# Expert-output gating moved to the PSUM evacuation on the Vector engine, with the shared expert folded into X early

A Trainium2 kernel in raw Bass, reviewed for correctness before it was run.

## The reference

~~~python
import math
import jax, jax.numpy as jnp
from jax import lax
import numpy as np
D_MODEL = 1024
BATCH = 1
SEQ = 256
DEPTH = 1
CHUNK = 64
D_MIX = D_MODEL
D_CONV = D_MIX // 2
CONV_K = 3
D_SSM = D_MIX - D_CONV
SSM_HEADDIM = 64
SSM_HEADS = D_SSM // SSM_HEADDIM
SSM_GROUPS = 2
SSM_STATE = 128
SSM_CONV_K = 4
D_XBC = D_SSM + 2 * SSM_GROUPS * SSM_STATE
D_IN_PROJ = 3 * D_CONV + D_SSM + D_XBC + SSM_HEADS
N_EXPERTS = 64
TOP_K = 8
N_EXPERT_GROUPS = 8
TOPK_GROUPS = 4
D_EXPERT = 256
D_SHARED = 256
ROUTED_SCALE = 2.5
EPS = 1e-6
kernel_name = "hybrid_conv_ssd_moe_adaln_block"
def rms_norm(x, g):
    xf = x.astype(jnp.float32)
    y = xf * lax.rsqrt(jnp.mean(xf * xf, axis=-1, keepdims=True) + EPS)
    return (y * g.astype(jnp.float32)).astype(x.dtype)
def modulate(h, shift, scale):
    return h * (1 + scale[:, None, :]) + shift[:, None, :]
def causal_dwconv(u, w):
    k, ch = w.shape
    return lax.conv_general_dilated(
        u, w[:, None, :].astype(u.dtype), window_strides=(1,), padding=[(k - 1, 0)],
        dimension_numbers=("NWC", "WIO", "NWC"), feature_group_count=ch)
def segsum(a):
    cs = jnp.cumsum(a, axis=-1)
    n = a.shape[-1]
    diff = cs[..., :, None] - cs[..., None, :]
    return jnp.where(jnp.tril(jnp.ones((n, n), dtype=bool)), diff, -jnp.inf)
def ssd_chunked(xh, dt, A, Bm, Cm):
    b, s, h, p = xh.shape
    g, n = Bm.shape[-2:]
    r = h // g
    nc = s // CHUNK
    x = xh.reshape(b, nc, CHUNK, g, r, p)
    dtc = dt.reshape(b, nc, CHUNK, g, r)
    Bc = Bm.reshape(b, nc, CHUNK, g, n)
    Cc = Cm.reshape(b, nc, CHUNK, g, n)
    a = jnp.moveaxis(dtc * A.reshape(g, r), 2, -1)
    a_cs = jnp.cumsum(a, axis=-1)
    dtx = x * dtc[..., None]
    cb = jnp.einsum("bclgn,bcsgn->bcgls", Cc, Bc)
    wts = cb[:, :, :, None] * jnp.exp(segsum(a))
    y_diag = jnp.einsum("bcgrls,bcsgrp->bclgrp", wts, dtx)
    decay_l = jnp.moveaxis(jnp.exp(a_cs[..., -1:] - a_cs), -1, 2)
    states = jnp.einsum("bclgn,bclgrp->bcgrpn", Bc, dtx * decay_l[..., None])
    chunk_decay = jnp.exp(a_cs[..., -1])
    def step(prev, inp):
        st, dec = inp
        return prev * dec[..., None, None] + st, prev
    init = jnp.zeros((b, g, r, p, n), jnp.float32)
    _, prev_states = lax.scan(step, init, (jnp.moveaxis(states, 1, 0), jnp.moveaxis(chunk_decay, 1, 0)))
    prev_states = jnp.moveaxis(prev_states, 0, 1)
    out_decay = jnp.moveaxis(jnp.exp(a_cs), -1, 2)
    y_off = jnp.einsum("bclgn,bcgrpn->bclgrp", Cc, prev_states) * out_decay[..., None]
    return (y_diag + y_off).reshape(b, s, h, p)
def short_conv_mixer(gate_b, gate_c, u, w):
    return gate_b * causal_dwconv(gate_c * u, w)
def ssd_mixer(z, xbc, dt_raw, conv_w, conv_b, dt_bias, a_log, d_skip, norm_g):
    b, s, _ = z.shape
    xbc = jax.nn.silu(causal_dwconv(xbc, conv_w) + conv_b.astype(xbc.dtype))
    gn = SSM_GROUPS * SSM_STATE
    xs, Bm, Cm = jnp.split(xbc.astype(jnp.float32), [D_SSM, D_SSM + gn], axis=-1)
    dt = jax.nn.softplus(dt_raw.astype(jnp.float32) + dt_bias.astype(jnp.float32))
    A = -jnp.exp(a_log.astype(jnp.float32))
    xh = xs.reshape(b, s, SSM_HEADS, SSM_HEADDIM)
    y = ssd_chunked(xh, dt, A, Bm.reshape(b, s, SSM_GROUPS, SSM_STATE), Cm.reshape(b, s, SSM_GROUPS, SSM_STATE))
    y = y + d_skip.astype(jnp.float32)[:, None] * xh
    y = y.reshape(b, s, D_SSM) * jax.nn.silu(z.astype(jnp.float32))
    return rms_norm(y, norm_g).astype(z.dtype)
def moe_ffn(h, w_router, router_bias, we_gate, we_up, we_down, ws_gate, ws_up, ws_down):
    b, s, d = h.shape
    t = h.reshape(b * s, d)
    scores = jax.nn.sigmoid(jnp.dot(t.astype(jnp.float32), w_router.astype(jnp.float32)))
    sel = scores + router_bias.astype(jnp.float32)
    grp = sel.reshape(-1, N_EXPERT_GROUPS, N_EXPERTS // N_EXPERT_GROUPS)
    grp_score = jnp.sum(lax.top_k(grp, 2)[0], axis=-1)
    _, grp_idx = lax.top_k(grp_score, TOPK_GROUPS)
    grp_mask = jnp.any(grp_idx[..., None] == jnp.arange(N_EXPERT_GROUPS), axis=-2)
    exp_mask = jnp.repeat(grp_mask, N_EXPERTS // N_EXPERT_GROUPS, axis=-1)
    _, idx = lax.top_k(jnp.where(exp_mask, sel, -jnp.inf), TOP_K)
    w = jnp.take_along_axis(scores, idx, axis=-1)
    w = w / jnp.sum(w, axis=-1, keepdims=True) * ROUTED_SCALE
    gates = jnp.sum(jax.nn.one_hot(idx, N_EXPERTS, dtype=jnp.float32) * w[..., None], axis=1).astype(t.dtype)
    out = (jax.nn.silu(t @ ws_gate) * (t @ ws_up)) @ ws_down
    for e in range(N_EXPERTS):
        hid = jax.nn.silu(t @ we_gate[e]) * (t @ we_up[e])
        out = out + gates[:, e:e + 1] * (hid @ we_down[e])
    return out.reshape(b, s, d)
def setup_inputs(seed: int = 0) -> dict:
    key = jax.random.key(seed)
    ks = iter(jax.random.split(key, 32))
    L = DEPTH
    def nrm(shape, scale):
        return jax.random.normal(next(ks), shape, jnp.float32) * scale
    x = nrm((BATCH, SEQ, D_MODEL), 1.0)
    c = nrm((BATCH, D_MODEL), 1.0)
    w_ada = nrm((L, D_MODEL, 6 * D_MODEL), 0.5 * D_MODEL ** -0.5)
    b_ada = nrm((L, 6 * D_MODEL), 0.02)
    norm_mix_g = 1.0 + nrm((L, D_MODEL), 0.02)
    w_in = nrm((L, D_MODEL, D_IN_PROJ), D_MODEL ** -0.5)
    conv_a_w = nrm((L, CONV_K, D_CONV), CONV_K ** -0.5)
    ssm_conv_w = nrm((L, SSM_CONV_K, D_XBC), SSM_CONV_K ** -0.5)
    ssm_conv_b = nrm((L, D_XBC), 0.02)
    dt0 = jnp.exp(jax.random.uniform(next(ks), (L, SSM_HEADS), jnp.float32, math.log(1e-3), math.log(1e-1)))
    ssm_dt_bias = dt0 + jnp.log(-jnp.expm1(-dt0))
    ssm_a_log = jnp.log(jax.random.uniform(next(ks), (L, SSM_HEADS), jnp.float32, 1.0, 16.0))
    ssm_d = 1.0 + nrm((L, SSM_HEADS), 0.1)
    ssm_norm_g = 1.0 + nrm((L, D_SSM), 0.02)
    w_out = nrm((L, D_MIX, D_MODEL), D_MIX ** -0.5)
    norm_ffn_g = 1.0 + nrm((L, D_MODEL), 0.02)
    w_router = nrm((L, D_MODEL, N_EXPERTS), D_MODEL ** -0.5)
    router_bias = nrm((L, N_EXPERTS), 0.01)
    we_gate = nrm((L, N_EXPERTS, D_MODEL, D_EXPERT), D_MODEL ** -0.5)
    we_up = nrm((L, N_EXPERTS, D_MODEL, D_EXPERT), D_MODEL ** -0.5)
    we_down = nrm((L, N_EXPERTS, D_EXPERT, D_MODEL), D_EXPERT ** -0.5)
    ws_gate = nrm((L, D_MODEL, D_SHARED), D_MODEL ** -0.5)
    ws_up = nrm((L, D_MODEL, D_SHARED), D_MODEL ** -0.5)
    ws_down = nrm((L, D_SHARED, D_MODEL), D_SHARED ** -0.5)
    norm_final_g = 1.0 + nrm((D_MODEL,), 0.02)
    return {"x": x, "c": c, "w_ada": w_ada, "b_ada": b_ada, "norm_mix_g": norm_mix_g,
            "w_in": w_in, "conv_a_w": conv_a_w, "ssm_conv_w": ssm_conv_w, "ssm_conv_b": ssm_conv_b,
            "ssm_dt_bias": ssm_dt_bias, "ssm_a_log": ssm_a_log, "ssm_d": ssm_d, "ssm_norm_g": ssm_norm_g,
            "w_out": w_out, "norm_ffn_g": norm_ffn_g, "w_router": w_router, "router_bias": router_bias,
            "we_gate": we_gate, "we_up": we_up, "we_down": we_down,
            "ws_gate": ws_gate, "ws_up": ws_up, "ws_down": ws_down, "norm_final_g": norm_final_g}
def reference(x, c, w_ada, b_ada, norm_mix_g, w_in, conv_a_w, ssm_conv_w, ssm_conv_b,
              ssm_dt_bias, ssm_a_log, ssm_d, ssm_norm_g, w_out, norm_ffn_g, w_router, router_bias,
              we_gate, we_up, we_down, ws_gate, ws_up, ws_down, norm_final_g):
    gn = SSM_GROUPS * SSM_STATE
    cuts = [D_CONV, 2 * D_CONV, 3 * D_CONV, 3 * D_CONV + D_SSM, 3 * D_CONV + D_SSM + D_XBC]
    for l in range(DEPTH):
        mod = (jnp.dot(c.astype(jnp.float32), w_ada[l].astype(jnp.float32)) + b_ada[l].astype(jnp.float32)).astype(x.dtype)
        sh1, sc1, g1, sh2, sc2, g2 = jnp.split(mod, 6, axis=-1)
        h = modulate(rms_norm(x, norm_mix_g[l]), sh1, sc1)
        proj = h @ w_in[l]
        cb, cc, cu, z, xbc, dt_raw = jnp.split(proj, cuts, axis=-1)
        y_a = short_conv_mixer(cb, cc, cu, conv_a_w[l])
        y_b = ssd_mixer(z, xbc, dt_raw, ssm_conv_w[l], ssm_conv_b[l], ssm_dt_bias[l],
                        ssm_a_log[l], ssm_d[l], ssm_norm_g[l])
        x = x + g1[:, None, :] * (jnp.concatenate([y_a, y_b], axis=-1) @ w_out[l])
        h = modulate(rms_norm(x, norm_ffn_g[l]), sh2, sc2)
        x = x + g2[:, None, :] * moe_ffn(h, w_router[l], router_bias[l], we_gate[l], we_up[l], we_down[l],
                                         ws_gate[l], ws_up[l], ws_down[l])
    return rms_norm(x, norm_final_g)
_drawn_inputs = setup_inputs
def setup_inputs(seed=0):
    import zlib
    import numpy as np
    out = dict(_drawn_inputs(seed))
    spreads = {}
    factors = {}
    for name, (base, spread) in spreads.items():
        noise = np.random.default_rng([zlib.crc32(name.encode()), seed]).standard_normal(out[name].shape)
        drawn = base * np.exp(spread * noise) if base else spread * noise
        out[name] = __import__('jax').numpy.asarray(drawn.astype(out[name].dtype))
    for name, factor in factors.items():
        out[name] = (out[name] * factor).astype(out[name].dtype)
    return out
~~~

## The kernel before

This version passed the check below.

Parts that the change does not touch are left out, as marked.

~~~python
from contextlib import ExitStack
import concourse.bass as bass
from concourse import mybir
P = 128
F32 = mybir.dt.float32
BF16 = mybir.dt.bfloat16
U32 = mybir.dt.uint32
ALU = mybir.AluOpType
ACT = mybir.ActivationFunctionType
AX = mybir.AxisListType
D = 1024
KD = D // P
TT = 2
TOK = TT * P
DC = 512
DS = 512
NH = 8
HD = 64
NG = 2
HPG = NH // NG
CBLK = DC // P
XB = (DS + 2 * NG * P) // P
CK = 3
SK = 4
EPS = 1e-6
NE = 64
TOPK = 8
NGR = 8
TOPG = 4
FE = 256
FT = FE // P
ROUTED_SCALE = 2.5
NSLOT = 5
PIECE = 768
LASTP = 776
SLOTW = KD * LASTP
GU = 2 * KD * FE
FIXED = 2
WIDE, MIXED, NARROW, PAIR = "wide", "mixed", "narrow", "pair"
UNITS = [[PAIR, NARROW, MIXED],
# ... lines 41 to 54 left out
KIND = [kind for unit in UNITS for kind in unit]
NPOS = len(KIND)
UNIT_OF = [i for i, unit in enumerate(UNITS) for _ in unit]
FIRST_POS = [UNIT_OF.index(i) for i in range(len(UNITS))]
ROWS = {WIDE: [128], MIXED: [96, 32], NARROW: [64], PAIR: [32, 32]}
EXPERTS = []
# ... lines 61 to 64 left out
PROC = [q for qs in EXPERTS for q in qs]
POS_OF = [p for q in range(NE) for p in range(NPOS) if q in EXPERTS[p]]
SLOT, USE = [2, 0, 1, 4, 3], [1] * NSLOT
# ... lines 68 to 70 left out
ROWS_OF = [ROWS[KIND[p]][EXPERTS[p].index(q)] for q, p in enumerate(POS_OF)]
N_ROWS = {rows: ROWS_OF[FIXED:].count(rows) for rows in (128, 96, 64, 32)}
N_OVER = {rows: sum(n for more, n in N_ROWS.items() if more > rows) for rows in N_ROWS}
RANK = [N_OVER[ROWS_OF[q]] + ROWS_OF[FIXED:q].count(ROWS_OF[q]) for q in range(FIXED, NE)]
MAXE = max(len([q for p in range(NPOS) if UNIT_OF[p] == i for q in EXPERTS[p]]) for i in range(len(UNITS)))
NCOL = 4
SLOT_COL = 256
PICK_COL = 320
BIG = 100000.0
R_CA, R_CS, R_CB, R_NG, R_NM = 0, CK * CBLK, CK * CBLK + SK * XB, CK * CBLK + SK * XB + XB, 56
R_BA = R_NM + KD
R_END = R_BA + 2 * KD
A, I, O, S = "ada", "in", "out", "shared"
LOADS = [(A, 0, 0), (A, 1, 1), (A, 2, 2), (I, 3, 3), (I, 2, 0), (A, 3, 1), (A, 4, 2), (I, 1, 1), (A, 5, 2),
         (I, 0, 3), (A, 6, 2), (O, 0, 0), (O, 1, 1), (A, 7, 2), (S, 0, 3), (A, 8, 2)]
ADA_COLS = 2 * D
ADA_K = [(0, 3), (3, 6), (6, 8)]
OUT_K = [(0, 6), (6, 8)]
OUT_ORDER = [4, 5, 6, 7, 2, 3, 0, 1]
ORDER = [21, 22, 23, 18, 19, 20, 16, 17, 12, 13, 14, 15, 8, 9, 10, 11, 6, 7, 4, 5, 2, 3, 0, 1]
CONVS = [5, 6, 7, 2, 3, 4, 0, 1]
LATE = 384
NQ = len(ORDER)
QB = 5
# ... lines 95 to 100 left out
def build(nc, x, c, w_ada, b_ada, norm_mix_g, w_in, conv_a_w, ssm_conv_w, ssm_conv_b, ssm_dt_bias,
          ssm_a_log, ssm_d, ssm_norm_g, w_out, norm_ffn_g, w_router, router_bias, we_gate, we_up,
          we_down, ws_gate, ws_up, ws_down, norm_final_g, out):
    with ExitStack() as ctx:
        def sb(name, shape, dt=F32):
            return ctx.enter_context(nc.sbuf_tensor(name, shape, dt))
        def sem(name):
            return ctx.enter_context(nc.semaphore(name))
        ring = sb("ring", [P, NSLOT - 1, SLOTW])
        X = sb("X", [P, TT, D])
        hT_at = nc.sbuf_base
        hT = sb("hT", [P, KD, TOK])
        MOD = sb("MOD", [P, 6 * D])
# ... lines 114 to 126 left out
        WR = sb("WR", [P, KD, NE])
        slotsp = WR[:, 0:4, :].rearrange("p (s k) n -> p s (k n)", s=2)
        slotsm = WR[:, 4:8, :].rearrange("p (s k) n -> p s (k n)", s=2)
        COL = sb("COL", [P, R_END])
# ... lines 131 to 141 left out
        RT = sb("RT", [P, TT, NE, NCOL], BF16)
# ... lines 143 to 158 left out
        PS = ctx.enter_context(nc.psum_tensor("PS", [P, 8, 512], F32))
# ... lines 160 to 164 left out
        XP = XPf.rearrange("p (b n) -> p b n", b=XB)
        CU = XPf[:, 0:CBLK * TOK].rearrange("p (b n) -> p b n", b=CBLK)
        CB = XPf[:, CBLK * TOK:2 * CBLK * TOK].rearrange("p (b n) -> p b n", b=CBLK)
        XC = part(XB * TOK).rearrange("p (b n) -> p b n", b=XB)
        SZ = part(CBLK * TOK).rearrange("p (b n) -> p b n", b=CBLK)
        CC = part(CBLK * 258).rearrange("p (b n) -> p b n", b=CBLK)
        DTX = part(TT * DS).rearrange("p (t n) -> p t n", t=TT)
        prm = DTX[0:R_END, 0, 0:P]
        Ef = part(3 * NH * P)
        E = Ef.rearrange("p (h v n) -> p v h n", v=3, h=NH)
        YC = part(KD * TOK).rearrange("p (b n) -> p b n", b=KD)
        CBT = part(3 * NG * P).rearrange("p (v g n) -> p v g n", v=3, g=NG)
        XN = YC.rearrange("p b n -> p (b n)").rearrange("p (t n) -> p t n", t=TT)
        T1 = Ef[:, 0:2 * D].rearrange("p (t n) -> p t n", t=TT)
        SQ = Ef[:, 0:CBLK * TOK].rearrange("p (b n) -> p b n", b=CBLK)
        RSB = Ef[:, CBLK * TOK:CBLK * TOK + 2 * TOK].rearrange("p (b n) -> p b n", b=2)
        AB = MOD[:, 0:TT * NH * P].rearrange("p (t h n) -> p t h n", t=TT, h=NH)
# ... lines 182 to 184 left out
        o[0] = 2 * TT * D
        SG = part(2 * FE).rearrange("p (b n) -> p b n", b=2)
        HID = part(2 * FE).rearrange("p (b n) -> p b n", b=2)
        HTT = part(2 * FE).rearrange("p (b n) -> p b n", b=2)
        y_at = arena_at + 4 * o[0]
        o[0] += 2 * D
        XTf = part(2 * KD * 256)
        XT = XTf.rearrange("p (b k n) -> p b k n", b=2, k=KD)
        scratch_at = o[0]
        H2P = arena[:, 0:2 * D].rearrange("p (t n) -> p t n", t=TT)
        SH = XTf[:, 0:TT * D].rearrange("p (t n) -> p t n", t=TT)
        Y = nc.alloc_sbuf_tensor_at("Y", [P, D], F32, offset=y_at)
        G = nc.alloc_sbuf_tensor_at("G", [P, 2, TT, 256], F32, offset=gffn_at)
        mod4_at = hT_at + 4 * (KD * TOK + 4 * D)
        SCAT = nc.alloc_sbuf_tensor_at("SCAT", [P, 2, TOK], F32, offset=mod4_at)
        onehot = nc.alloc_sbuf_tensor_at("onehot", [P, TT, MAXE, P], BF16, offset=arena_at + 4 * scratch_at)
        ring4 = nc.alloc_sbuf_tensor_at("ring4", [P, GU + FT * D], F32, offset=hT_at)
        o[0] = scratch_at
        W64 = TT * NE
        score = part(W64).rearrange("p (t e) -> p t e", t=TT)
        sel = part(W64).rearrange("p (t e) -> p t e", t=TT)
        msel = part(W64).rearrange("p (t e) -> p t e", t=TT)
        maskf = part(W64).rearrange("p (t e) -> p t e", t=TT)
        gates = part(W64).rearrange("p (t e) -> p t e", t=TT)
        top8 = part(TT * NGR * 8).rearrange("p (t g j) -> p t g j", t=TT, g=NGR)
# ... lines 210 to 293 left out
        shT_ready = sem("shT_ready")
        sy_ps = sem("sy_ps")
        sh_ready = sem("sh_ready")
        cur_copied = sem("cur_copied")
# ... lines 298 to 305 left out
        order_ps = sem("order_ps")
        order_ready = sem("order_ready")
        xT_ps = sem("xT_ps")
        xT_act = sem("xT_act")
        xT_dve = sem("xT_dve")
        gu_done = sem("gu_done")
        sg_ready = sem("sg_ready")
        hid_ready = sem("hid_ready")
        hidT_ps = sem("hidT_ps")
        hidT_ready = sem("hidT_ready")
        down_ps = sem("down_ps")
        y_ready = sem("y_ready")
        scat_ready = sem("scat_ready")
        summed = sem("summed")
        more_cap = sem("more_cap")
        more_cap_ps = sem("more_cap_ps")
        more_loaded = sem("more_loaded")
        more_onehot = sem("more_onehot")
        more_slot_ps = sem("more_slot_ps")
        more_slot = sem("more_slot")
        more_xT_ps = sem("more_xT_ps")
        more_xT = sem("more_xT")
        more_gu = sem("more_gu")
        more_sg = sem("more_sg")
        more_hid = sem("more_hid")
        more_hidT_ps = sem("more_hidT_ps")
        more_hidT = sem("more_hidT")
        more_down_ps = sem("more_down_ps")
        more_y = sem("more_y")
        more_scat = sem("more_scat")
        more_done = sem("more_done")
        fin_ss = sem("fin_ss")
        fin_ms = sem("fin_ms")
        fin_std = sem("fin_std")
# ... lines 340 to 344 left out
        block = ctx.enter_context(nc.Block())
        def bank(b):
            return PS[:, b, :]
        def ada_w(n):
# ... lines 349 to 358 left out
        def gu_cols(w, k, c=None):
            cols = w[:, :, k, :].rearrange("p a (n c) -> p a c n", c=FT)
            return cols if c is None else cols[:, :, c, :]
        def parts_before(p):
            return sum(2 if kind in (WIDE, MIXED) else 1 for kind in KIND[:p])
        def unit_cols(i):
# ... lines 365 to 385 left out
        def of_unit(i):
            return [q for p in range(FIRST_POS[i], FIRST_POS[i] + len(UNITS[i])) for q in EXPERTS[p]]
        def halves(p):
            return 2 if KIND[p] in (WIDE, MIXED) else 1
        def y_part(y, p, h):
            c0 = 512 * (halves(p) - 1 - h)
            return y[:, c0:c0 + 512]
        @block.sync
        def _(sp):
# ... lines 395 to 443 left out
            for q in range(FIXED, NE):
# ... lines 445 to 456 left out
                if before is not None:
                    if q - 1 >= NSLOT:
                        sp.wait_ge(down_ps, parts_before(POS_OF[PROC[q - 1 - NSLOT]] + 1))
                    elif SLOT[q - 1] == slot_of(load_no(S, 0)):
                        sp.wait_ge(sy_ps, TT)
                    load_down(SLOT[q - 1], we_down[0, before], down_loaded[SLOT[q - 1]])
                before = e
            sp.wait_ge(down_ps, parts_before(POS_OF[PROC[NE - 1 - NSLOT]] + 1))
            load_down(SLOT[NE - 1], we_down[0, before], down_loaded[SLOT[NE - 1]])
            sp.wait_ge(order_ready, 2)
# ... lines 467 to 480 left out
        def _(pool):
# ... lines 482 to 487 left out
            pool.affine_select(out=ident[:], in_=ident[:], compare_op=ALU.not_equal, fill=1.0, base=0,
                               pattern=[[-1, P]], channel_multiplier=1).then_inc(ident_ready, 1)
            pool.memset(MOD[:, 2 * D:6 * D], 0.0).then_inc(mod_zero, 1)
            link(pool.memset(ones[:], 1.0))
            link(pool.affine_select(out=tri[:], in_=ones[:], compare_op=ALU.is_ge, fill=0.0, base=0,
# ... lines 493 to 550 left out
        def _(act):
# ... lines 552 to 566 left out
            for t in range(TT):
                act.activation(XN[:, t, :], X[:, t, :], ACT.Square, accum_out=small[:, t:t + 1]).then_inc(ss_ready, 1)
            act.wait_ge(ms_ready, 1)
            act.activation(small[:, 4:6], small[:, 2:4], ACT.Sqrt).then_inc(std_ready, 1)
            act.wait_ge(rstd_ready, 1)
            act.wait_ge(ss_ready, TT)
            for t in range(TT):
                act.activation(XN[:, t, :], X[:, t, :], ACT.Copy, scale=small[:, 6 + t:7 + t]).then_inc(xn_ready, 1)
            act.dma_start(hrow[:, 0, :], ssm_dt_bias[0].partition_broadcast(P)).then_inc(hrow_in, 16)
            act.dma_start(hrow[:, 1, :], ssm_a_log[0].partition_broadcast(P)).then_inc(hrow_in, 16)
            act.wait_ge(prm_ps, 1)
            act.copy(COL[:], PS[:, 7, 0:R_END]).then_inc(col_ready, 1)
            act.wait_ge(xnT_ps, 1)
            for b in range(4):
                act.copy(hT[:, 2 * b:2 * b + 2, :].rearrange("p k n -> p (k n)"), bank(2 + b)).then_inc(xnT_ready, 1)
            act.wait_ge(mod_zero, 1)
            act.dma_start(MOD[0:1, 2 * D:6 * D], b_ada[0:1, 2 * D:6 * D]).then_inc(bada_in, 16)
            act.wait_ge(ab1_ready, 1)
            act.wait_ge(xnT_ready, 4)
# ... lines 586 to 609 left out
            for q, m in enumerate(ORDER):
# ... lines 611 to 614 left out
                if m >= 16:
                    act.copy(XP[:, m - 16, SK - 1:SK - 1 + TOK], src).then_inc(proj_evac, 1)
                elif m >= 12:
                    act.activation(SZ[:, m - 12, :], src, ACT.Silu).then_inc(proj_evac, 1)
                elif m >= 8:
                    act.copy(CU[:, m - 8, :], src).then_inc(proj_evac, 1)
                elif m >= 4:
                    act.copy(CC[:, m - 4, CK - 1:CK - 1 + TOK], src).then_inc(proj_evac, 1)
                else:
                    act.copy(CB[:, m, :], src).then_inc(proj_evac, 1)
                if q == 11:
                    for b in CONVS:
# ... lines 627 to 631 left out
                if q == 22:
                    act.wait_ge(yms_ready, 1)
                    act.activation(RSB[:, 0, :], RSB[:, 0, :], ACT.Sqrt).then_inc(ystd_ready, 1)
            def copy_mod_rows(rows):
                for r in rows:
                    act.wait_ge(modrow_ps, r + 1)
                    act.copy(MOD[:, 2 * D + 512 * r:2 * D + 512 * r + 512],
                             bank(r % 2)).then_inc(modrow_ready, 1)
            copy_mod_rows(range(6))
            def shared_silu(t):
                act.wait_ge(sgu_ps, t + 1)
                act.activation(SG[:, t, :], PS[:, 6 - 2 * t, 0:FE], ACT.Silu).then_inc(ssg_ready, 1)
            for t in range(TT):
                act.wait_ge(x2_ready, 2 * t + 2)
                act.activation(DTX[:, 0:2, :].rearrange("p t n -> p (t n)"), X[:, t, :], ACT.Square,
                               accum_out=small[:, t:t + 1]).then_inc(ss_ready, 1)
                act.wait_ge(ms_ready, t + 2)
                act.activation(small[:, 4 + t:5 + t], small[:, 2 + t:3 + t], ACT.Sqrt).then_inc(std_ready, 1)
                if t == 1:
                    copy_mod_rows(range(6, 8))
                act.wait_ge(h2_ready, t + 1)
                act.wait_ge(h2T_ps, t + 1)
                act.copy(hT[:, 0:4, t * P:(t + 1) * P], PS[:, 2 + 2 * t, :].rearrange("p (k n) -> p k n", k=4))
                act.copy(hT[:, 4:8, t * P:(t + 1) * P],
                         PS[:, 3 + 2 * t, :].rearrange("p (k n) -> p k n", k=4)).then_inc(h2T_ready, 1)
            act.wait_ge(logit_ps, TT)
# ... lines 658 to 660 left out
            def shared_hT(t):
                act.wait_ge(shT_ps, t + 1)
                act.copy(HTT[:, t, :], PS[:, 5, 0:FE]).then_inc(shT_ready, 1)
            shared_hT(0)
            shared_silu(1)
            shared_hT(1)
            def copy_xT(i, pairs):
                for j in pairs:
                    if j % 2 == 0:
                        _, w = unit_cols(i)
                        act.wait_ge(xT_ps, 4 * i + j + 1)
                        act.copy(XT[:, i % 2, 2 * j:2 * j + 2, 0:w],
                                 bank(xt_bank(4 * i + j)).rearrange("p (k n) -> p k n", k=2)[:, :, 0:w]).then_inc(xT_act, 1)
            def silu_gate(p):
                w = FE // 2 * halves(p)
                act.wait_ge(gu_done, p + 1)
                if p:
                    act.wait_ge(hid_ready, p)
                act.activation(SG[:, p % 2, 0:w], PS[:, 6, 0:w], ACT.Silu).then_inc(sg_ready, 1)
            def copy_hidT(p):
                w = FE // 2 * halves(p)
                act.wait_ge(hidT_ps, p + 1)
                act.copy(HTT[:, p % 2, 0:w], PS[:, 7, 0:w]).then_inc(hidT_ready, 1)
            def y_copy(p, h):
                act.wait_ge(down_ps, parts_before(p) + h + 1)
                act.copy(y_part(Y, p, h), bank(5)).then_inc(y_ready, 1)
            copy_xT(0, range(4))
            silu_gate(0)
            copy_hidT(0)
            for p in range(NPOS):
                if p + 1 < NPOS:
                    silu_gate(p + 1)
                else:
                    act.activation(small[:, 15:16], ident[:, 0:1], ACT.Sqrt)
                for pairs in gather_steps(p):
                    copy_xT(UNIT_OF[p] + 1, pairs)
                y_copy(p, 0)
                if p + 1 < NPOS:
                    copy_hidT(p + 1)
                if halves(p) == 2:
                    y_copy(p, 1)
            over = act.value_load(oflag[0:1, 0:1], min_val=0, max_val=1)
            with act.If(over > 0):
                for r in range(2):
                    with act.Fori(0, NE) as e:
                        for half in range(2):
                            act.wait_ge(more_xT_ps, e * 2 + (2 * NE * r + half + 1))
                            act.copy(XTf[:, 512 * half:512 * half + 512], bank(4)).then_inc(more_xT, 1)
                        act.wait_ge(more_gu, e + (NE * r + 1))
                        act.activation(SG[:, 0, :], PS[:, 6, 0:FE], ACT.Silu).then_inc(more_sg, 1)
                        act.wait_ge(more_hidT_ps, e + (NE * r + 1))
                        act.copy(HTT[:, 0, :], PS[:, 7, 0:FE]).then_inc(more_hidT, 1)
                        for half in range(2):
                            act.wait_ge(more_down_ps, e * 2 + (2 * NE * r + half + 1))
                            act.copy(Y[:, 512 * half:512 * half + 512], bank(5)).then_inc(more_y, 1)
            with act.Else():
                act.nop()
            for t in range(TT):
                act.wait_ge(fin_ss, t + 1)
                act.activation(SH[:, t, :], X[:, t, :], ACT.Square, accum_out=small[:, t:t + 1]).then_inc(ss_ready, 1)
                act.wait_ge(fin_ms, t + 1)
                act.activation(small[:, 4 + t:5 + t], small[:, 2 + t:3 + t], ACT.Sqrt).then_inc(fin_std, 1)
        @block.vector
        def _(dve):
            counts = {}
            def signal(ins, s):
                ins.then_inc(s, 1)
                counts[id(s)] = counts.get(id(s), 0) + 1
                return counts[id(s)]
            def link(ins, s=None):
                s = dve_step if s is None else s
                dve.wait_ge(s, signal(ins, s))
            def ada(j):
# ... lines 734 to 736 left out
                dve.wait_ge(loaded[slot_of(n)], loaded_count(n))
                dst = MOD[:, ADA_COLS * (j // 3):ADA_COLS * (j // 3) + ADA_COLS]
                for k in range(k0, k1):
                    ins = dve.scalar_tensor_tensor(out=dst, in0=w[:, k - k0, :], scalar=ccol[:, k:k + 1], in1=dst,
                                                   op0=ALU.mult, op1=ALU.add)
                    link(ins, ada_acc if k == k1 - 1 else None)
            dve.wait_ge(ss_ready, TT)
            link(dve.tensor_scalar(small[:, 2:4], small[:, 0:2], 1.0 / D, EPS, ALU.mult, ALU.add), ms_ready)
            dve.wait_ge(std_ready, 1)
            link(dve.reciprocal(small[:, 6:8], small[:, 4:6]), rstd_ready)
            dve.wait_ge(ada_used, 3)
            dve.tensor_copy(mod1, bank(1)).then_inc(mod1_ready, 1)
            dve.wait_ge(modcol_ps, 1)
            dve.wait_ge(col_ready, 1)
# ... lines 751 to 759 left out
            dve.wait_ge(consts, 1)
            link(dve.tensor_reduce(lastcols[:], ident[:].rearrange("p (g n) -> p n g", g=4)[:, 32 - NH:32, :], AX.X,
                                   ALU.add))
            dve.wait_ge(dtrow_ps, 1)
# ... lines 764 to 886 left out
            ada(8)
            dve.wait_ge(modrow_ready, 2)
            for t in range(TT):
                for h in range(2):
# ... lines 891 to 896 left out
                if t == 0:
                    dve.wait_ge(gains_in, 16 * 3)
                    dve.wait_ge(modrow_ready, 6)
                    link(dve.scalar_tensor_tensor(out=MOD[:, 4 * D:5 * D], in0=MOD[:, 4 * D:5 * D], scalar=1.0, in1=gffn[:],
                                                  op0=ALU.add, op1=ALU.mult))
# ... lines 902 to 958 left out
            def decode(i):
# ... lines 960 to 962 left out
                ps = PS[:, 7, SLOT_COL:SLOT_COL + n * NCOL].rearrange("p (e c) -> p e c", e=n)
                dve.tensor_scalar(tokf[:, cols], ps[:, :, 0], float(TOK), None, ALU.add).then_inc(slot_ready, 1)
                dve.tensor_reduce(gate[:, cols], ps[:, :, 1:4], AX.X, ALU.add).then_inc(slot_ready, 1)
            def sort_experts():
                ncol, kcol, rank, more, cap = (keycol[0:NE, i:i + 1] for i in range(5))
# ... lines 968 to 996 left out
            def copy_xT(i, pairs):
                for j in pairs:
                    if j % 2 == 1:
                        _, w = unit_cols(i)
                        dve.wait_ge(xT_ps, 4 * i + j + 1)
                        dve.tensor_copy(XT[:, i % 2, 2 * j:2 * j + 2, 0:w],
                                        bank(xt_bank(4 * i + j)).rearrange("p (k n) -> p k n", k=2)[:, :, 0:w]
                                        ).then_inc(xT_dve, 1)
            def hidden(p):
                w = FE // 2 * halves(p)
                dve.wait_ge(sg_ready, p + 1)
                dve.scalar_tensor_tensor(out=HID[:, p % 2, 0:w], in0=SG[:, p % 2, 0:w], scalar=gate[:, p:p + 1],
                                         in1=PS[:, 6, w:2 * w], op0=ALU.mult, op1=ALU.mult).then_inc(hid_ready, 1)
            def scatter_matrix(p):
                if p >= 2:
                    dve.wait_ge(summed, p - 1)
                dve.tensor_scalar(SCAT[:, p % 2, :], tokrow, tokf[:, p:p + 1], None,
                                  ALU.is_equal).then_inc(scat_ready, 1)
            sort_experts()
            shared_hidden(1)
            gather_matrix(0)
            overflow_flag()
            link(dve.tensor_tensor(gates, score, maskf, ALU.mult))
            link(dve.tensor_reduce(grank[:, :, 0:1], gates, AX.X, ALU.add))
            link(dve.reciprocal(grank[:, :, 0:1], grank[:, :, 0:1]))
            for t in range(TT):
                link(dve.tensor_scalar(gates[:, t, :], gates[:, t, :], grank[:, t, 0:1], ROUTED_SCALE,
                                       ALU.mult, ALU.mult))
            for part_no in range(3):
                rt = RT[:, :, :, 1 + part_no]
                link(dve.tensor_copy(rt, gates), rt_ready)
# ... lines 1028 to 1037 left out
            for p in range(NPOS):
                i, place = UNIT_OF[p], p - FIRST_POS[UNIT_OF[p]]
                if place == 0:
                    dve.wait_ge(slot_ready, 2 * (i + 1))
                if p + 1 < NPOS:
                    if UNIT_OF[p + 1] > i:
                        dve.wait_ge(slot_ready, 2 * (i + 2))
                    hidden(p + 1)
                if place == 0 and i + 1 < len(UNITS):
                    decode(i + 1)
                for part_no, pairs in enumerate(gather_steps(p)):
                    copy_xT(i + 1, pairs)
                    if part_no == 0:
                        scatter_matrix(p)
                if place == 1 and i + 2 < len(UNITS):
                    gather_matrix(i + 2)
                    one_hots(i + 2)
            over = dve.value_load(oflag[0:1, 0:1], min_val=0, max_val=1)
            with dve.If(over > 0):
                dve.wait_ge(summed, NPOS)
                dve.tensor_copy(capb[0:NE, :], keycol[0:NE, 4:5].to_broadcast([NE, P])).then_inc(more_cap, 1)
                dve.wait_ge(more_cap_ps, 1)
                for t in range(TT):
                    dve.tensor_tensor(rankm[:, t, :], rankm[:, t, :], PS[:, 7, 0:NE], ALU.subtract).then_inc(more_cap, 1)
                dve.wait_ge(more_cap, 1 + TT)
                dve.memset(small[:, 13:14], 0.0).then_inc(more_done, 1)
                for r in range(2):
                    if r:
                        dve.tensor_scalar(rankm[:], rankm[:], float(-P), None, ALU.add).then_inc(more_cap, 1)
                        dve.wait_ge(more_cap, 2 + TT)
                    with dve.Fori(0, NE) as e:
# ... lines 1069 to 1072 left out
                                              ALU.is_equal).then_inc(more_onehot, 1)
                        dve.tensor_copy(rtcur[:, :, 0:1, :], RT[:, :, bass.ds(e, 1), :]).then_inc(more_onehot, 1)
                        dve.wait_ge(more_slot_ps, e + (NE * r + 1))
                        dve.tensor_scalar(tokf[:, 0:1], PS[:, 7, 0:1], float(TOK), None, ALU.add).then_inc(more_slot, 1)
                        dve.tensor_reduce(gate[:, 0:1], PS[:, 7, 1:4], AX.X, ALU.add).then_inc(more_slot, 1)
                        dve.wait_ge(more_slot, e * 2 + (2 * NE * r + 2))
                        dve.tensor_scalar(SCAT[:, 0, :], tokrow, tokf[:, 0:1], None,
                                          ALU.is_equal).then_inc(more_scat, 1)
                        dve.wait_ge(more_sg, e + (NE * r + 1))
                        dve.scalar_tensor_tensor(out=HID[:, 0, :], in0=SG[:, 0, :], scalar=gate[:, 0:1],
                                                 in1=PS[:, 6, FE:2 * FE], op0=ALU.mult,
                                                 op1=ALU.mult).then_inc(more_hid, 1)
                        dve.wait_ge(more_done, e + (NE * r + 2))
            with dve.Else():
                dve.nop()
            dve.wait_ge(summed, NPOS)
            dve.wait_ge(modrow_ready, 8)
            for t in range(TT):
                link(dve.tensor_tensor(SH[:, t, :].rearrange("p (a n) -> p a n", a=2), PS[:, 2 * t:2 * t + 2, :],
                                       MOD[:, 5 * D:6 * D].rearrange("p (a n) -> p a n", a=2), ALU.mult))
                link(dve.tensor_tensor(X[:, t, :], X[:, t, :], SH[:, t, :], ALU.add), fin_ss)
            for t in range(TT):
                dve.wait_ge(ss_ready, 2 * TT + t + 1)
                link(dve.tensor_scalar(small[:, 2 + t:3 + t], small[:, t:t + 1], 1.0 / D, EPS, ALU.mult, ALU.add),
                     fin_ms)
                dve.wait_ge(fin_std, t + 1)
                link(dve.reciprocal(small[:, 8 + t:9 + t], small[:, 4 + t:5 + t]))
                link(dve.scalar_tensor_tensor(out=X[:, t, :], in0=X[:, t, :], scalar=small[:, 8 + t:9 + t],
                                              in1=gfin[:], op0=ALU.mult, op1=ALU.mult), out_ready)
        @block.tensor
        def _(pe):
            pe.wait_ge(ident_ready, 1)
            pe.wait_ge(params_in, 16 * 6)
            pe.transpose(PS[:, 7, 0:R_END], prm, ident[0:R_END, 0:R_END]).then_inc(prm_ps, 1)
            def ada_rows(part_no):
                n = load_no(A, part_no)
# ... lines 1109 to 1119 left out
            for k in range(KD):
                for t in range(TT):
                    m = pe.transpose(PS[:, 2 + k // 2, (k % 2) * TOK + t * P:(k % 2) * TOK + t * P + P],
                                     XN[:, t, k * P:(k + 1) * P], ident[:])
            m.then_inc(xnT_ps, 1)
            ada_rows(2)
            pe.wait_ge(mod1_ready, 1)
            for q in range(4):
                m = pe.matmul(PS[:, 0, q:2 * KD:4], mod1[:, q * P:(q + 1) * P], ident[:, 0:P:32], start=True, stop=True)
            m.then_inc(modcol_ps, 1)
            n3 = load_no(I, 3)
# ... lines 1131 to 1221 left out
            def mod_rows(r):
                c0 = 2 * D + 512 * r
                pe.wait_ge(ada_acc, 3 * (r // 4 + 1))
                if r >= 2:
                    pe.wait_ge(modrow_ready, r - 1)
                pe.matmul(bank(r % 2), ones[:], MOD[:, c0:c0 + 512], start=True, stop=True).then_inc(modrow_ps, 1)
            pe.wait_ge(y_used, CBLK)
            for r in range(4):
# ... lines 1230 to 1277 left out
            def shared_down(t):
                pe.wait_ge(shT_ready, t + 1)
                w = down_w(slot_of(ns))
                for h in range(2):
                    for cc in range(FT):
                        m = pe.matmul(bank(2 * t + h), HTT[:, t, cc * P:(cc + 1) * P], w[:, cc, 512 * h:512 * h + 512],
                                      start=(cc == 0), stop=(cc == FT - 1))
                m.then_inc(sy_ps, 1)
            def slot_values(i):
                pe.wait_ge(onehot_ready, 2 * sum(len(of_unit(j)) for j in range(i + 1)))
# ... lines 1288 to 1345 left out
            def hidden_transposes(p):
                pe.wait_ge(hid_ready, p + 1)
                for cc in range(halves(p)):
                    m = pe.transpose(PS[:, 7, cc * P:(cc + 1) * P], HID[:, p % 2, cc * P:(cc + 1) * P], ident[:])
                m.then_inc(hidT_ps, 1)
            def down(p, half):
                if half == 0:
                    pe.wait_ge(hidT_ready, p + 1)
                    for q in EXPERTS[p]:
                        pe.wait_ge(down_loaded[SLOT[q]], 16 * USE[q])
                pe.wait_ge(y_ready, parts_before(p) + half)
                w = [down_w(SLOT[q]) for q in EXPERTS[p]]
                for cc in range(FT):
                    if KIND[p] == WIDE:
                        m = pe.matmul(bank(5), HTT[:, p % 2, cc * P:(cc + 1) * P],
                                      w[0][:, cc, 512 * half:512 * half + 512], start=(cc == 0), stop=(cc == FT - 1))
                    elif KIND[p] == MIXED:
                        for r0, r1, u in ((0, 32, 0), (32, 64, 0), (64, 96, 0), (96, 128, 1)):
                            m = pe.matmul(PS[r0:r1, 5, :], HTT[:, p % 2, cc * P + r0:cc * P + r1],
                                          w[u][:, cc, 512 * half:512 * half + 512], start=(cc == 0),
                                          stop=(cc == FT - 1))
                    elif KIND[p] == NARROW:
                        for c in range(2):
                            m = pe.matmul(PS[64 * c:64 * c + 64, 5, :], HTT[:, p % 2, 64 * cc:64 * cc + 64],
                                          w[0][:, cc, 512 * c:512 * c + 512], start=(cc == 0), stop=(cc == FT - 1))
                    else:
                        for g in range(4):
                            c, sub = g // 2, g % 2
                            m = pe.matmul(PS[32 * g:32 * g + 32, 5, :],
                                          HTT[:, p % 2, 64 * cc + 32 * sub:64 * cc + 32 * sub + 32],
                                          w[sub][:, cc, 512 * c:512 * c + 512], start=(cc == 0), stop=(cc == FT - 1))
                m.then_inc(down_ps, 1)
            def add_up(p):
                pe.wait_ge(y_ready, parts_before(p + 1))
                pe.wait_ge(scat_ready, p + 1)
                for t in range(TT):
                    for c in range(2):
                        if halves(p) == 2:
                            m = pe.matmul(bank(2 * t + c), SCAT[:, p % 2, t * P:(t + 1) * P], y_part(Y, p, c),
                                          start=False, stop=True, skip_group_check=True)
                        else:
                            m = pe.matmul(bank(2 * t + c), SCAT[64 * c:64 * c + 64, p % 2, t * P:(t + 1) * P],
                                          Y[64 * c:64 * c + 64, 0:512], start=False, stop=True,
                                          skip_group_check=True)
                m.then_inc(summed, 1)
            h2_transposes(0)
            for r in range(6, 8):
                mod_rows(r)
            pe.wait_ge(gains_in, 16 * 3)
            logits(0)
            pe.wait_ge(loaded[slot_of(ns)], loaded_count(ns))
            shared_gate_up(0, range(0, 1))
            h2_transposes(1)
            shared_gate_up(0, range(1, 2))
            logits(1)
# ... lines 1401 to 1404 left out
            pe.matmul(PS[:, 7, 0:NE], trib[:], maskb[:, 0, :], start=True, stop=True)
            pe.matmul(PS[:, 7, NE:2 * NE], trib[:], maskb[:, 1, :], start=True, stop=False)
            pe.matmul(PS[:, 7, NE:2 * NE], onesb[:], maskb[:, 0, :], start=False, stop=True)
            pe.matmul(PS[:, 7, 2 * NE:3 * NE], onesb[:], maskb[:, 0, :], start=True, stop=False)
            pe.matmul(PS[:, 7, 2 * NE:3 * NE], onesb[:], maskb[:, 1, :], start=False, stop=True)
            pe.matmul(PS[0:NE, 7, 3 * NE:3 * NE + 2], maskb[:, 0, :], onesb[:, 0:2], start=True, stop=False)
            pe.matmul(PS[0:NE, 7, 3 * NE:3 * NE + 2], maskb[:, 1, :], onesb[:, 0:2], start=False,
                      stop=True).then_inc(rank_ps, 1)
            shared_gate_up(1, range(1, 2))
# ... lines 1414 to 1417 left out
            shared_hidden_transposes(0)
            pe.wait_ge(modrow_ready, 8)
            shared_down(0)
            shared_hidden_transposes(1)
# ... lines 1422 to 1460 left out
            with pe.If(over > 0):
                pe.wait_ge(more_cap, 1)
                pe.matmul(PS[:, 7, 0:NE], capb[0:NE, :], ident[0:NE, 0:NE], start=True, stop=True).then_inc(more_cap_ps, 1)
                for r in range(2):
                    with pe.Fori(0, NE) as e:
# ... lines 1466 to 1490 left out
                        for half in range(2):
                            if half:
                                pe.wait_ge(more_y, e * 2 + (2 * NE * r + 1))
                            for cc in range(FT):
                                m = pe.matmul(bank(5), HTT[:, 0, cc * P:(cc + 1) * P],
                                              down_w(0)[:, cc, 512 * half:512 * half + 512], start=(cc == 0),
                                              stop=(cc == FT - 1))
                            m.then_inc(more_down_ps, 1)
                        pe.wait_ge(more_y, e * 2 + (2 * NE * r + 2))
                        pe.wait_ge(more_scat, e + (NE * r + 1))
                        for t in range(TT):
# ... lines 1502 to 1508 left out
_INS = ["x", "c", "w_ada", "b_ada", "norm_mix_g", "w_in", "conv_a_w", "ssm_conv_w", "ssm_conv_b", "ssm_dt_bias",
        "ssm_a_log", "ssm_d", "ssm_norm_g", "w_out", "norm_ffn_g", "w_router", "router_bias", "we_gate", "we_up",
        "we_down", "ws_gate", "ws_up", "ws_down", "norm_final_g"]
_OUTS = [((1, 256, 1024), "float32")]
def kernel(**inputs):
# ... lines 1514 to 1519 left out
    for name in _INS:
        a = _np.ascontiguousarray(inputs[name])
        arrays[f"in_{name}_dram"] = a
        args.append(nc.dram_tensor(f"in_{name}_dram", a.shape, _mybir.dt.from_np(a.dtype), kind="ExternalInput").ap())
    for i, (shape, dtype) in enumerate(_OUTS):
        dt = _mybir.dt.from_np(_np.dtype(dtype))
        args.append(nc.dram_tensor(f"out_{i}_dram", shape, dt, kind="ExternalOutput").ap())
# ... lines 1527 to 1530 left out
~~~

## The change

The change takes the evacuation of the down-projection results away from the Scalar engine and does it on the Vector engine, multiplying by the second adaLN gate during the copy. A packed gate row, `gpair`, serves the positions whose two column halves sit on separate partition halves. The shared expert's output is gated and added to `X` during the first position, so banks 0-3 restart with `start=(p == 0)`. Only one add from PSUM into `X` per token tile then remains at the tail, and the Sqrt warm-up moves to after the overflow branch.

~~~diff
--- before.py
+++ after.py
@@ -193,8 +193,9 @@
         scratch_at = o[0]
         H2P = arena[:, 0:2 * D].rearrange("p (t n) -> p t n", t=TT)
         SH = XTf[:, 0:TT * D].rearrange("p (t n) -> p t n", t=TT)
         Y = nc.alloc_sbuf_tensor_at("Y", [P, D], F32, offset=y_at)
+        gpair = nc.alloc_sbuf_tensor_at("gpair", [P, 512], F32, offset=y_at + 4 * D)
         G = nc.alloc_sbuf_tensor_at("G", [P, 2, TT, 256], F32, offset=gffn_at)
         mod4_at = hT_at + 4 * (KD * TOK + 4 * D)
         SCAT = nc.alloc_sbuf_tensor_at("SCAT", [P, 2, TOK], F32, offset=mod4_at)
         onehot = nc.alloc_sbuf_tensor_at("onehot", [P, TT, MAXE, P], BF16, offset=arena_at + 4 * scratch_at)
@@ -314,8 +315,10 @@
         hidT_ps = sem("hidT_ps")
         hidT_ready = sem("hidT_ready")
         down_ps = sem("down_ps")
         y_ready = sem("y_ready")
+        gpair_ready = sem("gpair_ready")
+        shared_added = sem("shared_added")
         scat_ready = sem("scat_ready")
         summed = sem("summed")
         more_cap = sem("more_cap")
         more_cap_ps = sem("more_cap_ps")
@@ -680,26 +683,18 @@
             def copy_hidT(p):
                 w = FE // 2 * halves(p)
                 act.wait_ge(hidT_ps, p + 1)
                 act.copy(HTT[:, p % 2, 0:w], PS[:, 7, 0:w]).then_inc(hidT_ready, 1)
-            def y_copy(p, h):
-                act.wait_ge(down_ps, parts_before(p) + h + 1)
-                act.copy(y_part(Y, p, h), bank(5)).then_inc(y_ready, 1)
             copy_xT(0, range(4))
             silu_gate(0)
             copy_hidT(0)
             for p in range(NPOS):
                 if p + 1 < NPOS:
                     silu_gate(p + 1)
-                else:
-                    act.activation(small[:, 15:16], ident[:, 0:1], ACT.Sqrt)
                 for pairs in gather_steps(p):
                     copy_xT(UNIT_OF[p] + 1, pairs)
-                y_copy(p, 0)
                 if p + 1 < NPOS:
                     copy_hidT(p + 1)
-                if halves(p) == 2:
-                    y_copy(p, 1)
             over = act.value_load(oflag[0:1, 0:1], min_val=0, max_val=1)
             with act.If(over > 0):
                 for r in range(2):
                     with act.Fori(0, NE) as e:
@@ -709,13 +704,11 @@
                         act.wait_ge(more_gu, e + (NE * r + 1))
                         act.activation(SG[:, 0, :], PS[:, 6, 0:FE], ACT.Silu).then_inc(more_sg, 1)
                         act.wait_ge(more_hidT_ps, e + (NE * r + 1))
                         act.copy(HTT[:, 0, :], PS[:, 7, 0:FE]).then_inc(more_hidT, 1)
-                        for half in range(2):
-                            act.wait_ge(more_down_ps, e * 2 + (2 * NE * r + half + 1))
-                            act.copy(Y[:, 512 * half:512 * half + 512], bank(5)).then_inc(more_y, 1)
             with act.Else():
                 act.nop()
+            act.activation(small[:, 15:16], ident[:, 0:1], ACT.Sqrt)
             for t in range(TT):
                 act.wait_ge(fin_ss, t + 1)
                 act.activation(SH[:, t, :], X[:, t, :], ACT.Square, accum_out=small[:, t:t + 1]).then_inc(ss_ready, 1)
                 act.wait_ge(fin_ms, t + 1)
@@ -1011,8 +1004,18 @@
                 if p >= 2:
                     dve.wait_ge(summed, p - 1)
                 dve.tensor_scalar(SCAT[:, p % 2, :], tokrow, tokf[:, p:p + 1], None,
                                   ALU.is_equal).then_inc(scat_ready, 1)
+            def gated(p, h):
+                g = MOD[:, 5 * D + 512 * h:5 * D + 512 * h + 512] if halves(p) == 2 else gpair[:]
+                dve.wait_ge(down_ps, parts_before(p) + h + 1)
+                dve.tensor_tensor(y_part(Y, p, h), bank(5), g, ALU.mult).then_inc(y_ready, 1)
+            def add_shared():
+                dve.wait_ge(sy_ps, TT)
+                for t in range(TT):
+                    link(dve.tensor_tensor(T1[:, t, :].rearrange("p (a n) -> p a n", a=2), PS[:, 2 * t:2 * t + 2, :],
+                                           MOD[:, 5 * D:6 * D].rearrange("p (a n) -> p a n", a=2), ALU.mult))
+                    link(dve.tensor_tensor(X[:, t, :], X[:, t, :], T1[:, t, :], ALU.add), shared_added)
             sort_experts()
             shared_hidden(1)
             gather_matrix(0)
             overflow_flag()
@@ -1048,11 +1051,19 @@
                 for part_no, pairs in enumerate(gather_steps(p)):
                     copy_xT(i + 1, pairs)
                     if part_no == 0:
                         scatter_matrix(p)
+                if p == 0:
+                    dve.wait_ge(modrow_ready, 8)
+                    dve.tensor_copy(gpair[0:64, :], MOD[0:64, 5 * D:5 * D + 512]).then_inc(gpair_ready, 1)
+                    dve.tensor_copy(gpair[64:128, :], MOD[64:128, 5 * D + 512:6 * D]).then_inc(gpair_ready, 1)
+                    dve.wait_ge(gpair_ready, 2)
+                    add_shared()
                 if place == 1 and i + 2 < len(UNITS):
                     gather_matrix(i + 2)
                     one_hots(i + 2)
+                for h in range(halves(p)):
+                    gated(p, h)
             over = dve.value_load(oflag[0:1, 0:1], min_val=0, max_val=1)
             with dve.If(over > 0):
                 dve.wait_ge(summed, NPOS)
                 dve.tensor_copy(capb[0:NE, :], keycol[0:NE, 4:5].to_broadcast([NE, P])).then_inc(more_cap, 1)
@@ -1081,17 +1092,20 @@
                         dve.wait_ge(more_sg, e + (NE * r + 1))
                         dve.scalar_tensor_tensor(out=HID[:, 0, :], in0=SG[:, 0, :], scalar=gate[:, 0:1],
                                                  in1=PS[:, 6, FE:2 * FE], op0=ALU.mult,
                                                  op1=ALU.mult).then_inc(more_hid, 1)
+                        for half in range(2):
+                            cols = slice(512 * half, 512 * half + 512)
+                            dve.wait_ge(more_down_ps, e * 2 + (2 * NE * r + half + 1))
+                            dve.tensor_tensor(Y[:, cols], bank(5), MOD[:, 5 * D + 512 * half:5 * D + 512 * half + 512],
+                                              ALU.mult).then_inc(more_y, 1)
                         dve.wait_ge(more_done, e + (NE * r + 2))
             with dve.Else():
                 dve.nop()
             dve.wait_ge(summed, NPOS)
-            dve.wait_ge(modrow_ready, 8)
             for t in range(TT):
-                link(dve.tensor_tensor(SH[:, t, :].rearrange("p (a n) -> p a n", a=2), PS[:, 2 * t:2 * t + 2, :],
-                                       MOD[:, 5 * D:6 * D].rearrange("p (a n) -> p a n", a=2), ALU.mult))
-                link(dve.tensor_tensor(X[:, t, :], X[:, t, :], SH[:, t, :], ALU.add), fin_ss)
+                link(dve.tensor_tensor(X[:, t, :].rearrange("p (a n) -> p a n", a=2), PS[:, 2 * t:2 * t + 2, :],
+                                       X[:, t, :].rearrange("p (a n) -> p a n", a=2), ALU.add), fin_ss)
             for t in range(TT):
                 dve.wait_ge(ss_ready, 2 * TT + t + 1)
                 link(dve.tensor_scalar(small[:, 2 + t:3 + t], small[:, t:t + 1], 1.0 / D, EPS, ALU.mult, ALU.add),
                      fin_ms)
@@ -1377,16 +1391,18 @@
                 m.then_inc(down_ps, 1)
             def add_up(p):
                 pe.wait_ge(y_ready, parts_before(p + 1))
                 pe.wait_ge(scat_ready, p + 1)
+                if p == 0:
+                    pe.wait_ge(shared_added, TT)
                 for t in range(TT):
                     for c in range(2):
                         if halves(p) == 2:
                             m = pe.matmul(bank(2 * t + c), SCAT[:, p % 2, t * P:(t + 1) * P], y_part(Y, p, c),
-                                          start=False, stop=True, skip_group_check=True)
+                                          start=(p == 0), stop=True, skip_group_check=True)
                         else:
                             m = pe.matmul(bank(2 * t + c), SCAT[64 * c:64 * c + 64, p % 2, t * P:(t + 1) * P],
-                                          Y[64 * c:64 * c + 64, 0:512], start=False, stop=True,
+                                          Y[64 * c:64 * c + 64, 0:512], start=(p == 0), stop=True,
                                           skip_group_check=True)
                 m.then_inc(summed, 1)
             h2_transposes(0)
             for r in range(6, 8):
~~~

## The check

The check is the build for the chip, then a run in the instruction-level simulator with its race detector on. The run must end, and the outputs must be finite and agree with the reference within bounds. The ways it can end:

A. it passes
B. a data race: two accesses to the same memory (SBUF, PSUM or DRAM) that nothing orders, a PSUM bank conflict among them
C. a semaphore race: a wait that different increments can meet, or an increment or clear that is not ordered with a wait and can change what the wait sees
D. deadlock or hang: instructions wait on each other for ever, whether the build finds the cycle, the simulator stops, or the run times out
E. NaN or inf turns up in an output or on the way
F. wrong values: finite, but they differ from the reference by more than the check allows
G. a read of memory that was never written or still holds another tile's data, or an access out of bounds
H. the build refuses the kernel: no space, an operand or instruction that the hardware rules do not allow, or a check of the builder such as low-precision accumulation
I. the chip stops the program with an error

## The review, before the run

**Least trusted place: `T1` in `add_shared`.** `T1 = Ef[:, 0:2 * D]` is a view from the mixer layout of the arena. `add_shared` runs at `p == 0`, when the FFN layout is live in the same bytes.

- Mixer offsets, in floats, take `XPf` as 8·259 = 2072, first in the arena; its definition is not shown. Then `XC` ends at 4120, `SZ` at 5144, `CC` at 6176 and `DTX` at 7200. `Ef` starts at 7200, so `T1` covers 7200..9248.
- FFN offsets start from `o[0] = 2 * TT * D` = 4096. `SG`, `HID` and `HTT` end at 5632, and `o[0] += 2 * D` reserves 5632..7680. `Y` takes 5632..6656 and `gpair` 6656..7168. `XTf` is 7680..11776, so `XT[:, 0]` is 7680..9728.

`T1` therefore overwrites most of `XT[:, 0]`, the gathered tokens of unit 0. If `XPf` lay outside the arena, `T1` would start at 5128 and hit `HTT`, `Y` and `gpair` instead. No plausible start makes it free.

Is `XT[:, 0]` dead by then? Unit 0 is `[PAIR, NARROW, MIXED]`, positions 0 to 2. On Vector, trip 0 runs `hidden(1)`, which proves that the gate/up matmuls of positions 0 and 1 are done. Position 2 shares PSUM bank 6, so its gate/up must follow `hidden(1)`, and it still reads `XT[:, 0]`.

`add_shared` waits for `sy_ps`, `modrow_ready` and `gpair_ready`. None of these covers the gate/up of position 2. The `xT_ps` waits cover it only if PE issues that gate/up before unit 1's transposes, which is unlikely.

The other direction is ordered through `pe.wait_ge(shared_added, TT)` in `add_up(0)`. If PE issues gate/up of position 2 before `add_up(0)`, the natural way to hide the evacuation, the write and the read are unordered. If it issues it after, the matmul reads gated shared output as tokens and the values are wrong. The PE loop is not shown. The flipped halves in `y_part` suggest that `add_up` is delayed, which favours the race.

**Closed suspicions**

- Bank restart: position 0 is PAIR, so each of banks 0-3 gets exactly one full 128×512 matmul with `start=True`. The Trainium skill's PSUM page says such a matmul clears the written bits and overwrites. Later positions accumulate.
- Banks 0-3, DVE read against PE write: `sy_ps >= TT` comes before the read. `shared_added` gets two increments, and `add_up(0)` waits for 2.
- Bank 5: `gated` waits for `parts_before(p) + h + 1` and increments `y_ready` once per part, as `y_copy` did. `down` waits on the same counts.
- `Y` reuse: `down_ps` still stands behind PE program order, as with the old copy.
- `gpair`: PAIR and NARROW put columns 512c on partitions 64c..64c+63, and the two copies match. The wait for 2 precedes use. It sits in the reserved second half of the Y area.
- `MOD[:, 5D:6D]`: `ring4` ends at `MOD[:, 4D]` and `SCAT` at 4D+512. `modrow_ready >= 8` now comes before first use.
- `HTT` on ACT without the `down_ps` wait: `copy_hidT` waits for `hidT_ps`, after the older `down` in PE order.
- Overflow path: `more_y` still rises by two per expert. ACT feeds `more_hidT` before DVE waits for `more_down_ps`.
- Tail: `X = PS + X` has one PSUM input, and `fin_ss` still rises twice. ACT writes `SH` only after `summed` reached `NPOS`.

**Remaining doubt.** `gated` now stands behind `decode` and `copy_xT` on DVE. A cycle could come from `slot_values` standing after a PE wait for this position's `y_ready`, such as the one in the second `down` half of a wide position. The old ACT order already put its share of the transpose copies before `y_copy(p, 0)`, but `decode` is open.

Chances: A 0.11, B 0.58, C 0.01, D 0.06, E 0.02, F 0.19, G 0.02, H 0.01, I 0.00

Forecast: B

## The result

The version failed with a data race.

~~~text
RaceCondition: Single-core race (core 0)
WRITE(arena) without proper synchronization with prior op READ(arena) which is PE instruction #504, but this WRITE is only synchronized with PE instructions through #494.
Prior Instruction I-5752 :  PE Matmult wait:S[gu_loaded1]>=64 out=[dt.float32@PS_set+3072:[[4096, 32], [1, 512]]] in=[dt.float32@ring_set+12416:[[24832, 128], [2048, 2], [1, 2], [2, 128]], dt.float32@arena_set+7808:[[13352, 128], [1, 32]]] start_tensor_calc=True stop_tensor_calc=False tile_size=(128, 32) tile_position=(0, 0) 
Current Instruction I-4314 : DVE TensorTensor wait:S[sy_ps]>=2 out=[dt.float32@arena_set+7208:[[13352, 128], [1, 1024]]] in=[dt.float32@PS_set:[[4096, 128], [1, 1024]], dt.float32@MOD_set+5120:[[6144, 128], [1, 1024]]] op=AluOpType.mult  update:S[dve_step]++1
~~~

## The repair

A later version passed the same check. Against the failing version:

~~~diff
--- before.py
+++ after.py
@@ -186,18 +186,19 @@
         SG = part(2 * FE).rearrange("p (b n) -> p b n", b=2)
         HID = part(2 * FE).rearrange("p (b n) -> p b n", b=2)
         HTT = part(2 * FE).rearrange("p (b n) -> p b n", b=2)
         y_at = arena_at + 4 * o[0]
         o[0] += 2 * D
         XTf = part(2 * KD * 256)
         XT = XTf.rearrange("p (b k n) -> p b k n", b=2, k=KD)
         scratch_at = o[0]
         H2P = arena[:, 0:2 * D].rearrange("p (t n) -> p t n", t=TT)
+        GS = arena[:, 2 * D:4 * D].rearrange("p (t n) -> p t n", t=TT)
         SH = XTf[:, 0:TT * D].rearrange("p (t n) -> p t n", t=TT)
         Y = nc.alloc_sbuf_tensor_at("Y", [P, D], F32, offset=y_at)
         gpair = nc.alloc_sbuf_tensor_at("gpair", [P, 512], F32, offset=y_at + 4 * D)
         G = nc.alloc_sbuf_tensor_at("G", [P, 2, TT, 256], F32, offset=gffn_at)
         mod4_at = hT_at + 4 * (KD * TOK + 4 * D)
         SCAT = nc.alloc_sbuf_tensor_at("SCAT", [P, 2, TOK], F32, offset=mod4_at)
         onehot = nc.alloc_sbuf_tensor_at("onehot", [P, TT, MAXE, P], BF16, offset=arena_at + 4 * scratch_at)
         ring4 = nc.alloc_sbuf_tensor_at("ring4", [P, GU + FT * D], F32, offset=hT_at)
         o[0] = scratch_at
@@ -1006,21 +1007,21 @@
                 dve.tensor_scalar(SCAT[:, p % 2, :], tokrow, tokf[:, p:p + 1], None,
                                   ALU.is_equal).then_inc(scat_ready, 1)
             def gated(p, h):
                 g = MOD[:, 5 * D + 512 * h:5 * D + 512 * h + 512] if halves(p) == 2 else gpair[:]
                 dve.wait_ge(down_ps, parts_before(p) + h + 1)
                 dve.tensor_tensor(y_part(Y, p, h), bank(5), g, ALU.mult).then_inc(y_ready, 1)
             def add_shared():
                 dve.wait_ge(sy_ps, TT)
                 for t in range(TT):
-                    link(dve.tensor_tensor(T1[:, t, :].rearrange("p (a n) -> p a n", a=2), PS[:, 2 * t:2 * t + 2, :],
+                    link(dve.tensor_tensor(GS[:, t, :].rearrange("p (a n) -> p a n", a=2), PS[:, 2 * t:2 * t + 2, :],
                                            MOD[:, 5 * D:6 * D].rearrange("p (a n) -> p a n", a=2), ALU.mult))
-                    link(dve.tensor_tensor(X[:, t, :], X[:, t, :], T1[:, t, :], ALU.add), shared_added)
+                    link(dve.tensor_tensor(X[:, t, :], X[:, t, :], GS[:, t, :], ALU.add), shared_added)
             sort_experts()
             shared_hidden(1)
             gather_matrix(0)
             overflow_flag()
             link(dve.tensor_tensor(gates, score, maskf, ALU.mult))
             link(dve.tensor_reduce(grank[:, :, 0:1], gates, AX.X, ALU.add))
             link(dve.reciprocal(grank[:, :, 0:1], grank[:, :, 0:1]))
             for t in range(TT):
                 link(dve.tensor_scalar(gates[:, t, :], gates[:, t, :], grank[:, t, 0:1], ROUTED_SCALE,
~~~

## Which parts matter

Each of these was run through the same check:

- only the part of the repair at lines 195 to 195 (from `SH = XTf[:, 0:TT * D].rearrange("p (t n) -> p t n", t=TT)`) of the failing version: failed with a data race, as before

## Why

**The fault.** `add_shared` uses `T1` as scratch for the gated shared output: `link(dve.tensor_tensor(T1[:, t, :].rearrange("p (a n) -> p a n", a=2), PS[:, 2 * t:2 * t + 2, :],`. `T1 = Ef[:, 0:2 * D]` belongs to the mixer layout of `arena`. At `p == 0` the FFN layout is live in the same bytes.

**The bytes.**
- The tool gives the write as `arena_set+7208`, 1024 elements. That is `T1[:, 0, :]`, floats 7208..8231. `T1[:, 1, :]` follows at 8232..9255.
- The FFN layout starts from `o[0] = 2 * TT * D` = 4096. `SG`, `HID` and `HTT` take 512 floats each, which reaches 5632. `o[0] += 2 * D` then puts `XTf` at 7680.
- The read is 32 floats at 7808 = 7680 + 128. That is `XT[:, 0, 0, 128:160]`, buffer 0, k = 0.

**Which position reads there.** Unit 0 is `[PAIR, NARROW, MIXED]`. With `ROWS`, its widths are 64, 64 and 128. If `unit_cols`, which is left out, packs them in order, column 128 is the first column of position 2. The output offset 3072 is 6 · 512, so the matmul writes bank 6, the gate/up bank. The read is therefore the first gate/up matmul of position 2.

The overwritten range holds position 2's columns for k = 0 to 5. At k = 6 only columns 0..39 are hit.

**The missing order.** In trip 0 the Vector engine runs `hidden(1)`, `decode(1)`, its `copy_xT` share and `scatter_matrix(0)`. It then reaches `add_shared()`, whose wait is `dve.wait_ge(sy_ps, TT)`. Together its waits cover PE only through #494, and the read is PE #504.

In the other direction `pe.wait_ge(shared_added, TT)` in `add_up(0)` holds PE back; `down(1, 0)` also waits for a `y_ready` that the Vector engine raises after `add_shared()`. The reported write precedes every `shared_added` increment, yet the read had already been issued. So position 2's gate/up stands before `add_up(0)` in PE order, and nothing orders the two accesses.

**The repair.** It adds `GS = arena[:, 2 * D:4 * D]`, floats 2048..4095, and uses it for both the product and the add into `X`. Those bytes lie above `H2P` (0..2047) and below `SG` (4096). No FFN buffer in the printed code uses them.

This cures the fault: the scratch no longer shares bytes with `XT`, and no wait was added. Using `GS` as the output of the product removes the racing write. The add must read the same buffer for the values to be right. The definition alone was run and failed with a data race as before, since nothing used `GS`. The two uses alone would name an undefined `GS`; that was not run.

Another route might be to wait in `add_shared` for `gu_done` to reach 3 before writing `T1`. That was not run, and the omitted PE loop would have to be checked for a cycle first.

**Not settled.** The evidence does not show what PE #494 is, or the PE loop itself. It also does not show who else used `arena` 2048..4095 in the omitted lines, beyond the repaired version passing.

## On a chip

It would do harm on a chip: if the Vector write lands before position 2's gate/up matmuls have read their columns, they take gated shared output as tokens and give wrong values. This rests on the overlap in the code and on the Trainium skill's "Trainium Architecture — The Big Picture", which says that engines run in parallel and that unsynchronised access to the same memory is a real hazard.

## The review in hindsight

The review was right in both cause and letter. The deciding step was to recompute both layouts of `arena` and then ask who still reads `XT[:, 0]`: "Position 2 shares PSUM bank 6, so its gate/up must follow `hidden(1)`, and it still reads `XT[:, 0]`." The tool's read at 7808 and output in bank 6 match that position.

Its start of 7200 for `Ef` was 8 floats low. It took `XPf` as 2072 floats and said that the definition was not shown; the tool's 7208 fits 2080. The overlap with `XT[:, 0]` stands, 8 floats longer at its end.

The choice between race and wrong values rested on weak support: "The flipped halves in `y_part` suggest that `add_up` is delayed". The flipped halves say nothing direct about where PE issues position 2's gate/up. The PE loop that would decide it is left out above, and the review kept 0.19 on wrong values.

## What to carry to other kernels

When work moves to an earlier or later phase, recompute the byte range of every scratch view it uses against the layout that is live at the new place. A view named for an earlier phase may now lie over another phase's operands. For each overlap, look for waits that cover every earlier reader and writer of those bytes, and that hold the next user back until the scratch is done with; a wait on the operation's own inputs, such as `sy_ps` here, does not by itself cover its destination. Where the live layout leaves bytes without a user, moving the scratch there removes this overlap without adding a wait; check that the earlier phase's users of those bytes are ordered before it too.
